# Two-layer macaron trunk: gated FFNs, short convolution, gated recurrence, layer norms

A Trainium2 kernel in Tile, and a series of changes to it. Each change is traced through the code, then its result is given.

The kernel builds a list of weight units and a list of steps for two layers of FFN, mixer and FFN, then walks the steps while keeping up to `LOOK` units emitted ahead. Each unit is loaded by DMA into a `raw` tile and split into a rounded high part, on ScalarE except for the first half of the first unit, and a remainder on VectorE, and `mm_cols` sums three products per block on TensorE. Most intermediate activations live in tag `s` of pool `act` with `NSLOT` slots, and every PSUM result takes one of eight banks of tag `w`. The mixer runs the order in `MIX`: projections, convolutions, gates, `sqrt_all`, the scan in `lru`, and the two output branches. Recorded reads and writes order the engines, and a slot passes to its next tile once every access to the old one is done.

## The reference

~~~python
import math
import jax, jax.numpy as jnp
from jax import lax
import numpy as np
D_MODEL = 1024
BATCH = 1
SEQ = 256
DEPTH = 2
D_CONV = D_MODEL
CONV_GROUPS = 8
SHORT_CONV_K = 3
D_RNN = D_MODEL
RNN_HEADS = 4
RNN_HEAD_DIM = D_RNN // RNN_HEADS
RNN_CONV_K = 4
LRU_C = 8.0
N_BRANCH = 2
D_FF = 2816
D_IN = 3 * D_CONV + 2 * D_RNN + N_BRANCH * D_MODEL
SPLITS = (D_CONV, 2 * D_CONV, 3 * D_CONV, 3 * D_CONV + D_RNN, 3 * D_CONV + 2 * D_RNN)
ALPHA = (2.0 * DEPTH) ** 0.25
BETA = (8.0 * DEPTH) ** -0.25
LN_EPS = 1e-5
kernel_name = "hybrid_shortconv_rglru_macaron_deepnorm"
def layer_norm(x, g, b):
    xf = x.astype(jnp.float32)
    mu = jnp.mean(xf, axis=-1, keepdims=True)
    var = jnp.mean(jnp.square(xf - mu), axis=-1, keepdims=True)
    y = (xf - mu) * lax.rsqrt(var + LN_EPS)
    return (y * g.astype(jnp.float32) + b.astype(jnp.float32)).astype(x.dtype)
def causal_depthwise_conv(x, w, k):
    s = x.shape[1]
    xp = jnp.pad(x, ((0, 0), (k - 1, 0), (0, 0)))
    out = xp[:, 0:s, :] * w[0]
    for i in range(1, k):
        out = out + xp[:, i:i + s, :] * w[i]
    return out
def swiglu(x, w1, w2):
    g, u = jnp.split(x @ w1, 2, axis=-1)
    return (jax.nn.silu(g) * u) @ w2
def rg_lru(x, gate_in, gate_rec, a_param):
    s = x.shape[1]
    log_a = -LRU_C * gate_rec * jax.nn.softplus(-a_param)
    a = jnp.exp(log_a)
    mult = jnp.sqrt(-jnp.expm1(2.0 * log_a))
    is_start = (jnp.arange(s) == 0)[None, :, None]
    mult = jnp.where(is_start, 1.0, mult)
    b = x * gate_in * mult
    def combine(left, right):
        a1, b1 = left
        a2, b2 = right
        return a1 * a2, a2 * b1 + b2
    _, h = lax.associative_scan(combine, (a, b), axis=1)
    return h
def hybrid_mixer(x, w_in, b_merge, sc_w, rc_w, rc_b, rg_w, rg_b, a_param,
                 w_out_conv, w_out_rnn, w_o):
    bsz, s, _ = x.shape
    proj = x @ w_in
    b_gate, c_gate, v, x_r, y_r, g_logits = jnp.split(proj, SPLITS, axis=-1)
    y_a = (b_gate * causal_depthwise_conv(c_gate * v, sc_w, SHORT_CONV_K)) @ w_out_conv
    xc = causal_depthwise_conv(x_r, rc_w, RNN_CONV_K) + rc_b
    xh = xc.reshape(bsz, s, RNN_HEADS, RNN_HEAD_DIM)
    gates = jnp.einsum('bshi,ghij->gbshj', xh, rg_w).reshape(2, bsz, s, D_RNN)
    gates = jax.nn.sigmoid((gates + rg_b[:, None, None, :]).astype(jnp.float32))
    h = rg_lru(xc.astype(jnp.float32), gates[0], gates[1],
               a_param.astype(jnp.float32)).astype(x.dtype)
    y_b = (h * jax.nn.gelu(y_r)) @ w_out_rnn
    g_a, g_b = jnp.split(jax.nn.sigmoid(g_logits + b_merge), 2, axis=-1)
    return (g_a * y_a + g_b * y_b) @ w_o
def setup_inputs(seed: int = 0) -> dict:
    key = jax.random.key(seed)
    ks = jax.random.split(key, 20)
    f32 = jnp.float32
    nrm = lambda k, shape, scale: jax.random.normal(k, shape, f32) * scale
    x = jax.random.normal(ks[0], (BATCH, SEQ, D_MODEL), f32)
    w_in = nrm(ks[1], (DEPTH, D_MODEL, D_IN), D_MODEL ** -0.5)
    b_merge = nrm(ks[2], (DEPTH, N_BRANCH * D_MODEL), 0.1)
    sc_w = nrm(ks[3], (DEPTH, SHORT_CONV_K, D_CONV), SHORT_CONV_K ** -0.5)
    rc_w = nrm(ks[4], (DEPTH, RNN_CONV_K, D_RNN), RNN_CONV_K ** -0.5)
    rc_b = nrm(ks[5], (DEPTH, D_RNN), 0.02)
    rg_w = nrm(ks[6], (DEPTH, 2, RNN_HEADS, RNN_HEAD_DIM, RNN_HEAD_DIM), RNN_HEAD_DIM ** -0.5)
    rg_b = nrm(ks[7], (DEPTH, 2, D_RNN), 0.1)
    u = jax.random.uniform(ks[8], (DEPTH, D_RNN), f32, 0.9, 0.999)
    s_a = u ** (1.0 / LRU_C)
    a_param = jnp.log(s_a) - jnp.log1p(-s_a)
    w_out_conv = nrm(ks[9], (DEPTH, D_CONV, D_MODEL), D_CONV ** -0.5)
    w_out_rnn = nrm(ks[10], (DEPTH, D_RNN, D_MODEL), D_RNN ** -0.5)
    w_o = nrm(ks[11], (DEPTH, D_MODEL, D_MODEL), BETA * D_MODEL ** -0.5)
    ffn_w1 = nrm(ks[12], (DEPTH, 2, D_MODEL, 2 * D_FF), D_MODEL ** -0.5)
    ffn_w2 = nrm(ks[13], (DEPTH, 2, D_FF, D_MODEL), BETA * D_FF ** -0.5)
    ln_g = 1.0 + nrm(ks[14], (DEPTH, 3, D_MODEL), 0.02)
    ln_b = nrm(ks[15], (DEPTH, 3, D_MODEL), 0.02)
    return {"x": x, "w_in": w_in, "b_merge": b_merge, "sc_w": sc_w, "rc_w": rc_w,
            "rc_b": rc_b, "rg_w": rg_w, "rg_b": rg_b, "a_param": a_param,
            "w_out_conv": w_out_conv, "w_out_rnn": w_out_rnn, "w_o": w_o,
            "ffn_w1": ffn_w1, "ffn_w2": ffn_w2, "ln_g": ln_g, "ln_b": ln_b}
def reference(x, w_in, b_merge, sc_w, rc_w, rc_b, rg_w, rg_b, a_param,
              w_out_conv, w_out_rnn, w_o, ffn_w1, ffn_w2, ln_g, ln_b):
    for l in range(DEPTH):
        x = layer_norm(ALPHA * x + 0.5 * swiglu(x, ffn_w1[l, 0], ffn_w2[l, 0]),
                       ln_g[l, 0], ln_b[l, 0])
        mix = hybrid_mixer(x, w_in[l], b_merge[l], sc_w[l], rc_w[l], rc_b[l], rg_w[l],
                           rg_b[l], a_param[l], w_out_conv[l], w_out_rnn[l], w_o[l])
        x = layer_norm(ALPHA * x + mix, ln_g[l, 1], ln_b[l, 1])
        x = layer_norm(ALPHA * x + 0.5 * swiglu(x, ffn_w1[l, 1], ffn_w2[l, 1]),
                       ln_g[l, 2], ln_b[l, 2])
    return x
_drawn_inputs = setup_inputs
def setup_inputs(seed=0):
    import zlib
    import numpy as np
    out = dict(_drawn_inputs(seed))
    spreads = {}
    factors = {'b_merge': 5.035, 'rc_b': 3.927, 'rg_b': 8.0}
    for name, (base, spread) in spreads.items():
        noise = np.random.default_rng([zlib.crc32(name.encode()), seed]).standard_normal(out[name].shape)
        drawn = base * np.exp(spread * noise) if base else spread * noise
        out[name] = __import__('jax').numpy.asarray(drawn.astype(out[name].dtype))
    for name, factor in factors.items():
        out[name] = (out[name] * factor).astype(out[name].dtype)
    return out
~~~

## The kernel

This version passes the check below.

~~~python
import math
from contextlib import ExitStack, nullcontext
import concourse.bass as bass
import concourse.tile as tile
from concourse import mybir
from concourse.masks import make_identity
from concourse._compat import with_exitstack
F32 = mybir.dt.float32
F32R = mybir.dt.float32r
AF = mybir.ActivationFunctionType
ALU = mybir.AluOpType
P = 128
NBUF = 6
NRAW = 3
NSLOT = 15
PAD = 128
OFF = 112
LAG = 3
LOOK = 6
WARM = 8
NFILL = 2
AHEAD = 400
MIX = [
    (t.rstrip("0123"), int(t[-1]) if t[-1].isdigit() else 0)
    for t in (
        "c0 x0 x1 v0 x2 x3 rg0 c1 rg1 b0 v1 rg2 b1 rg3 c2 v2 b2 c3 v3 b3 sqrt lru0 lru1 "
        "wc0 wc1 wc2 lru2 wc3 ga0 ga1 lru3 ga2 ga3 y0 y1 y2 y3 gb2 gb3 gb0 gb1 wr0 wr1 wr2 wr3"
    ).split()
]
class Unit:
    def __init__(self, srcs, shape):
        self.srcs, self.shape, self.off, self.raw = srcs, shape, 0, None
@with_exitstack
def trunk_kernel(
    ctx: ExitStack,
    tc: tile.TileContext,
    x: bass.AP,
    w_in: bass.AP,
    b_merge: bass.AP,
    sc_w: bass.AP,
    rc_w: bass.AP,
    rc_b: bass.AP,
    rg_w: bass.AP,
    rg_b: bass.AP,
    a_param: bass.AP,
    w_out_conv: bass.AP,
    w_out_rnn: bass.AP,
    w_o: bass.AP,
    ffn_w1: bass.AP,
    ffn_w2: bass.AP,
    ln_g: bass.AP,
    ln_b: bass.AP,
    out: bass.AP,
):
    nc = tc.nc
    _, S, D = x.shape
    DEPTH = w_in.shape[0]
    DFF = ffn_w2.shape[2]
    NT = S // P
    KD = D // P
    KF = DFF // P
    NPF = KF // 2
    ALPHA = (2.0 * DEPTH) ** 0.25
    EPS = 1e-5
    GC = math.sqrt(2.0 / math.pi)
    NPAIR = KD // 2
    const = ctx.enter_context(tc.tile_pool(name="const", bufs=1))
    praw = ctx.enter_context(tc.tile_pool(name="praw", bufs=NRAW))
    phi = ctx.enter_context(tc.tile_pool(name="phi", bufs=NBUF))
    plo = ctx.enter_context(tc.tile_pool(name="plo", bufs=NBUF))
    act = ctx.enter_context(tc.tile_pool(name="act", bufs=NSLOT))
    small = ctx.enter_context(tc.tile_pool(name="small", bufs=4))
    pw = ctx.enter_context(tc.tile_pool(name="pw", bufs=8, space=bass.MemoryType.PSUM))
    def slot(name, dt=F32):
        return act.tile([P, 2, S], dt, tag="s", name=name)
    def bank(name):
        return pw.tile([P, 512], F32, tag="w", name=name)
    def f(ap):
        return ap.bitcast(F32)
    ident = const.tile([P, P], F32, name="ident")
    xtok = const.tile([P, NT, D], F32, name="xtok")
    xh = const.tile([P, KD, S], F32R, name="xh")
    xl = const.tile([P, KD, S], F32R, name="xl")
    yh = const.tile([P, KD * S + 128], F32R, name="yh")
    yl = const.tile([P, KD * S + 128], F32R, name="yl")
    gB = const.tile([P, D], F32, name="gB")
    bB = const.tile([P, D], F32, name="bB")
    NV = 13 * KD
    O_BM, O_SC, O_RC, O_RB, O_RG, O_A = 0, 2 * KD, 5 * KD, 9 * KD, 10 * KD, 12 * KD
    vec = const.tile([P, DEPTH, NV], F32, name="vec")
    hbm = const.tile([P, DEPTH, 2 * KD], F32, name="hbm")
    hrg = const.tile([P, DEPTH, 2 * KD], F32, name="hrg")
    sp2 = const.tile([P, DEPTH, KD], F32, name="sp2")
    tiny = const.tile([P, 1], F32, name="tiny")
    mhalf = const.tile([P, 1], F32, name="mhalf")
    def load_x(hh):
        for t in range(NT):
            cols = slice(hh * 512, (hh + 1) * 512)
            nc.sync.dma_start(out=xtok[:, t, cols], in_=x[0, t * P : (t + 1) * P, cols])
    rows = []
    def load_vectors():
        r = slot("rows")[:NV, :, :P]
        for src, o, n in (
            (b_merge, O_BM, 2 * KD),
            (sc_w.rearrange("l k d -> l (k d)"), O_SC, 3 * KD),
            (rc_w.rearrange("l k d -> l (k d)"), O_RC, 4 * KD),
            (rc_b, O_RB, KD),
            (rg_b.rearrange("l k d -> l (k d)"), O_RG, 2 * KD),
            (a_param, O_A, KD),
        ):
            nc.sync.dma_start(out=r[o : o + n], in_=src.rearrange("l (r p) -> r l p", p=P))
        rows.extend(r[:, l, :] for l in range(DEPTH))
    def vectors_pe():
        ps = bank("vps")
        for l in range(DEPTH):
            nc.tensor.transpose(ps[:, l * NV : (l + 1) * NV], rows[l], ident[:NV, :NV])
        nc.scalar.copy(vec.rearrange("p l v -> p (l v)"), ps[:, : DEPTH * NV])
    def vectors_post():
        nc.vector.tensor_scalar_mul(hbm, vec[:, :, O_BM : O_BM + 2 * KD], 0.5)
        nc.vector.tensor_scalar_mul(hrg, vec[:, :, O_RG : O_RG + 2 * KD], 0.5)
        a = vec[:, :, O_A : O_A + KD]
        shp = [P, DEPTH, KD]
        t = {n: const.tile(shp, F32, name=f"sp_{n}") for n in ("na", "e", "base", "d", "q", "acc")}
        nc.vector.scalar_tensor_tensor(t["na"], a, -1.0, a, op0=ALU.mult, op1=ALU.min)
        nc.gpsimd.memset(t["base"], math.e)
        nc.gpsimd.tensor_tensor(t["e"], t["base"], t["na"], op=ALU.pow)
        nc.vector.tensor_scalar_add(t["d"], t["e"], 2.0)
        nc.vector.reciprocal(t["d"], t["d"])
        nc.vector.tensor_mul(t["d"], t["d"], t["e"])
        nc.vector.tensor_mul(t["q"], t["d"], t["d"])
        nc.vector.tensor_scalar_mul(t["acc"], t["q"], 1.0 / 19)
        for n in (17, 15, 13, 11, 9, 7, 5, 3):
            nc.vector.scalar_tensor_tensor(
                t["acc"], t["acc"], 1.0 / n, t["q"], op0=ALU.add, op1=ALU.mult
            )
        nc.vector.scalar_tensor_tensor(t["acc"], t["acc"], 1.0, t["d"], op0=ALU.add, op1=ALU.mult)
        nc.vector.tensor_scalar(t["na"], a, -1.0, 0.0, op0=ALU.mult, op1=ALU.max)
        nc.vector.scalar_tensor_tensor(
            t["na"], t["acc"], 2.0, t["na"], op0=ALU.mult, op1=ALU.add
        )
        nc.vector.tensor_scalar_mul(sp2, t["na"], 2.0)
    units = []
    last_mm = [None]
    gate = [None, 0]
    def unit(srcs, shape):
        units.append(Unit(srcs, shape))
        return units[-1]
    def unit_a(w, c0):
        return unit([(0, w[:, c0 : c0 + 256].rearrange("(k p) c -> p k c", p=P))], (KD, 256))
    def unit_b(w, q):
        return unit([(0, w[q * 256 : (q + 1) * 256, :].rearrange("(k p) c -> p k c", p=P))], (2, D))
    def unit_half(parts, h):
        n = 512 // len(parts)
        srcs = []
        for i, (w, c0) in enumerate(parts):
            s = w[h * 512 : (h + 1) * 512, c0 : c0 + n].rearrange("(k p) c -> p k c", p=P)
            srcs.append((i * n, s))
        u = unit(srcs, (4, 512))
        u.off = OFF
        return u
    def load_unit(u, parts=1):
        u.raw = praw.tile([P, 2048], F32, tag="raw", name="raw")
        u.hi = phi.tile([P, 2048 + PAD], F32R, tag="hi", name="hi")[:, u.off : u.off + 2048]
        u.lo = plo.tile([P, 2048 + PAD], F32R, tag="lo", name="lo")[:, u.off : u.off + 2048]
        view = lambda t: t.rearrange("p (a b) -> p a b", b=u.shape[-1])
        u.h, u.l = view(u.hi), view(u.lo)
        n = u.shape[0] // parts
        for i in range(parts):
            ks = slice(i * n, (i + 1) * n)
            for c0, src in u.srcs:
                u.load = nc.sync.dma_start(out=view(u.raw)[:, ks, c0 : c0 + src.shape[-1]], in_=src[:, ks])
    def high(u, i=0, parts=1, copy=None):
        part = slice(i * 2048 // parts, (i + 1) * 2048 // parts)
        (copy or nc.scalar.copy)(u.hi[:, part], u.raw[:, part])
    def low(u, i=0, parts=1):
        part = slice(i * 2048 // parts, (i + 1) * 2048 // parts)
        with tc.issue_after(gate[0]) if gate[1] else nullcontext():
            nc.vector.tensor_sub(u.lo[:, part], u.raw[:, part], f(u.hi[:, part]))
        gate[1] = max(gate[1] - 1, 0)
    def emit_unit(u):
        if u.raw is None:
            load_unit(u)
        high(u)
        low(u)
    def mm(ps, lhs, rhs, first, last):
        last_mm[0] = nc.tensor.matmul(ps, lhs, rhs, start=first, stop=last).ins
        return last_mm[0]
    def mm_cols(ps, u, c, xs, first=True, last=True):
        for k, ah, al in xs:
            mm(ps, u.h[:, k, c : c + P], ah, first and k == xs[0][0], False)
        for k, ah, al in xs:
            mm(ps, u.h[:, k, c : c + P], al, False, False)
        for k, ah, al in xs:
            mm(ps, u.l[:, k, c : c + P], ah, False, last and k == xs[-1][0])
    def row(t, k, n, shift=0):
        return t[:, shift + k * S : shift + (k + n) * S]
    def split(name, v, j=NPAIR, shift=0):
        if j < NPAIR:
            h, lo = (row(t, 2 * j, 2, shift).rearrange("p (a b) -> p a b", b=S) for t in (yh, yl))
        else:
            h, lo = slot(name + "h", F32R), slot(name + "l", F32R)
        nc.scalar.copy(h, v)
        nc.vector.tensor_sub(lo, v, f(h))
        return h, lo
    steps = []
    def step(pe=None, post=None, free=0, need=()):
        steps.append((pe, post, free, need))
    def x_pairs():
        return [(k, xh[:, k, :], xl[:, k, :]) for k in range(KD)]
    def warm_up(n):
        ps = bank("warm")
        for i in range(n):
            nc.tensor.matmul(ps, warm[:, :P], warm, start=True, stop=True)
    def turn(t, hh):
        ps = bank("xT")
        for i in range(4):
            c = 4 * hh + i
            nc.tensor.transpose(ps[:, i * P : (i + 1) * P], xtok[:, t, c * P : (c + 1) * P], ident)
        v = ps.rearrange("p (k s) -> p k s", s=P)
        dh = xh[:, 4 * hh : 4 * hh + 4, t * P : (t + 1) * P]
        dl = xl[:, 4 * hh : 4 * hh + 4, t * P : (t + 1) * P]
        nc.scalar.copy(dh, v)
        return dl, v, dh
    def rest(dl, v, dh):
        return nc.vector.tensor_sub(dl, v, f(dh))
    def transpose_x(t, hh):
        return rest(*turn(t, hh))
    def load_gb(l, n, behind):
        with tc.issue_after(behind.load.ins):
            nc.sync.dma_start(out=gB, in_=ln_g[l, n : n + 1, :].broadcast_to([P, D]))
            nc.sync.dma_start(out=bB, in_=ln_b[l, n : n + 1, :].broadcast_to([P, D]))
    def layer_norm(t, acc, c, last):
        st = small.tile([P, len(acc), 6], F32, tag="st", name="st")
        mv = small.tile([P, 2], F32, tag="mv", name="mv")
        rs = small.tile([P, 1], F32, tag="rs", name="rs")
        z = xtok[:, t, :]
        for i, (c0, n, ps) in enumerate(acc):
            zc = z[:, c0 : c0 + n]
            nc.vector.scalar_tensor_tensor(zc, ps, c, zc, op0=ALU.mult, op1=ALU.add)
            nc.vector.bn_stats(st[:, i, :], zc)
        nc.vector.bn_aggr(mv, st)
        nc.vector.tensor_scalar_add(rs, mv[:, 1:2], EPS)
        nc.gpsimd.tensor_tensor(rs, rs, mhalf, op=ALU.pow)
        for hh in range(2):
            s_ = slice(hh * 512, (hh + 1) * 512)
            nc.vector.scalar_tensor_tensor(z[:, s_], z[:, s_], mv[:, 0:1], gB[:, s_], op0=ALU.subtract, op1=ALU.mult)
            nc.vector.scalar_tensor_tensor(z[:, s_], z[:, s_], rs, bB[:, s_], op0=ALU.mult, op1=ALU.add)
            if last:
                nc.sync.dma_start(out=out[0, t * P : (t + 1) * P, s_], in_=z[:, s_])
            elif t == 0:
                transpose_x(t, hh)
    def form_b(us, stat, c, l, n, last, between=None):
        Q = len(us)
        cuts = [[(0, 512), (512, 512)] for _ in range(NT)]
        if last:
            cuts[NT - 1] = [(0, 512), (512, 256), (768, 256)]
        acc = {}
        def pe(q, t, i):
            c0, n_ = cuts[t][i]
            if q == 0:
                acc[t, i] = bank("acc")[:, :n_]
            for kk in range(2):
                sh, sl = stat(q, kk, t)
                wh, wl = us[q].h[:, kk, c0 : c0 + n_], us[q].l[:, kk, c0 : c0 + n_]
                mm(acc[t, i], sh, wh, q == 0 and kk == 0, False)
                mm(acc[t, i], sl, wh, False, False)
                mm(acc[t, i], sh, wl, False, q == Q - 1 and kk == 1)
        for q in range(Q - LAG):
            step(lambda q=q: [pe(q, t, i) for t in range(NT) for i in range(len(cuts[t]))],
                 (lambda: load_gb(l, n, us[0])) if q == 0 else None, 1, [us[q]])
            if q == 1 and between:
                step(between)
        for t in range(NT):
            for i in range(len(cuts[t])):
                for q in range(Q - LAG, Q):
                    free = int(last and t == NT - 1 and i == len(cuts[t]) - 1)
                    step(lambda q=q, t=t, i=i: pe(q, t, i), None, free, [us[q]])
            def norm(t=t):
                with tc.high_priority(offset=AHEAD):
                    layer_norm(t, [(*cuts[t][i], acc[t, i]) for i in range(len(cuts[t]))], c, last)
            step(None, norm)
    def filler(us, post, tokens_first):
        ps, behind = {}, [None]
        nb = len(us) // 2
        def pe(t, b, h, lo_=0, hi_=3):
            if h == 0 and lo_ == 0:
                ps[t, b] = bank("fill")
            u, p_, o = us[2 * b + h], ps[t, b], t * P
            ks = [4 * h + kk for kk in range(4)]
            for n, (x_, w_) in list(enumerate(((xh, u.h), (xl, u.h), (xh, u.l))))[lo_:hi_]:
                for kk, k in enumerate(ks):
                    ins = mm(p_, x_[:, k, o : o + P], w_[:, kk, :], n == 0 and k == 0, n == 2 and k == KD - 1)
            behind[0] = ins
        def turn_second():
            with tc.high_priority(offset=AHEAD), tc.issue_after(behind[0]):
                transpose_x(1, 0)
                gate[:] = [transpose_x(1, 1).ins, LAG]
        def opening():
            for t in range(NT):
                ps[t, 0] = bank("fill")
            def go(h, i, act, w, last=False):
                for t in range(NT):
                    for kk in (2 * i, 2 * i + 1):
                        k = 4 * h + kk
                        first = act is xh and w is us[0].h and k == 0
                        mm(ps[t, 0], act[:, k, t * P : (t + 1) * P], w[:, kk, :], first, last and k == KD - 1)
            with tc.manual_schedule(engines={nc.tensor.engine, nc.scalar.engine, nc.vector.engine}):
                warm_up(WARM)
                xs = [turn(t, 0) for t in range(NT)]
                warm_up(WARM // 2 - 1)
                rest(*xs[0])
                for h in range(2):
                    u = us[h]
                    for i in range(2):
                        high(u, i, 2, nc.vector.tensor_copy if h + i == 0 else None)
                        go(h, i, xh, u.h)
                        if h + i == 0:
                            rest(*xs[1])
                        if (h, i) == (0, 1):
                            xs = [turn(t, 1) for t in range(NT)]
                        if h == 1 and i == 0:
                            for x_ in xs:
                                rest(*x_)
                        low(u, i, 2)
                        go(h, i, xl, u.h)
                        go(h, i, xh, u.l, last=True)
        order = [(t, b, h) for t in range(NT) for b in range(nb) for h in range(2)]
        if not tokens_first:
            step(opening, lambda: [post(t, 0, ps[t, 0]) for t in range(NT)], 2, us[:2])
            order = [(t, b, h) for b in range(1, nb) for h in range(2) for t in range(NT)]
        for i, (t, b, h) in enumerate(order):
            if tokens_first and i == len(order) // 2 - 1:
                step(lambda t=t, b=b, h=h: pe(t, b, h, 0, 2))
                step(turn_second, None, LAG)
                step(lambda t=t, b=b, h=h: pe(t, b, h, 2, 3), lambda t=t, b=b: post(t, b, ps[t, b]), 0, [us[2 * b + h]])
                continue
            step(lambda t=t, b=b, h=h: pe(t, b, h), (lambda t=t, b=b: post(t, b, ps[t, b])) if h == 1 else None,
                 int(t == 1), [us[2 * b + h]])
        step(None, lambda: nc.scalar.mul(xtok, xtok, ALPHA))
    def ffn(l, i, n, last):
        w1, w2 = ffn_w1[l, i], ffn_w2[l, i]
        hs = {}
        opens = (l, i) == (0, 0)
        nfill = NFILL if opens else 1
        fill = [unit_half([(w1, 256 * b), (w1, DFF + 256 * b)], h) for b in range(nfill) for h in range(2)]
        ga, up = {}, {}
        for j in range(nfill, NPF):
            ga[j] = unit_a(w1, 256 * j)
            up[j] = unit_a(w1, DFF + 256 * j)
        qs = list(range(nfill, NPF - LAG)) + list(range(nfill)) + list(range(NPF - LAG, NPF))
        us = [unit_b(w2, q) for q in qs]
        def swish(g, u, shape, name):
            v = slot(name)
            o = v.rearrange("p a b -> p (a b)")[:, : shape]
            nc.scalar.activation(o, g, AF.Tanh, scale=0.5)
            nc.vector.scalar_tensor_tensor(o, o, 1.0, g, op0=ALU.add, op1=ALU.mult)
            nc.vector.tensor_mul(o, o, u)
            return v
        tok = {}
        def post_fill(t, b, ps):
            tok[t, b] = swish(ps[:, 0:256], ps[:, 256:512], 256, "hf")
        filler(fill, post_fill, not opens)
        def fill_transposes(b):
            ps = bank("hT")
            h, lo = slot("h0h", F32R), slot("h0l", F32R)
            for t in range(NT):
                v = tok[t, b].rearrange("p a b -> p (a b)")
                for c in range(2):
                    with tc.issue_after(last_mm[0]):
                        nc.tensor.transpose(
                            ps[:, c * S + t * P : c * S + (t + 1) * P], v[:, c * P : (c + 1) * P], ident
                        )
            p3 = ps.rearrange("p (c s) -> p c s", s=S)
            nc.scalar.copy(h, p3)
            nc.vector.tensor_sub(lo, p3, f(h))
            hs[b] = h, lo
        banks = {}
        def pe(j, which, u):
            b = bank("gu")
            banks[j, which] = b
            for c in range(2):
                mm_cols(b[:, c * S : (c + 1) * S], u, c * P, x_pairs())
        def post(j):
            v = swish(banks[j, 0], banks[j, 1], 512, "hv")
            hs[j] = split("h", v, j - 5 if 5 <= j < 9 else NPAIR, 16)
        for j in range(nfill, NPF):
            step(lambda j=j: pe(j, 0, ga[j]), None, 1, [ga[j]])
            step(lambda j=j: pe(j, 1, up[j]), lambda j=j: post(j), 1, [up[j]])
        def first_blocks():
            for b in range(nfill):
                fill_transposes(b)
        form_b(us, lambda q, kk, t: [v[:, kk, t * P : (t + 1) * P] for v in hs[qs[q]]], 0.25, l, n, last, first_blocks)
    def mixer(l, n):
        w = w_in[l]
        fill = [unit_half([(w, 6 * D)], h) for h in range(2)]
        cols = {"c": (w, D), "v": (w, 2 * D), "b": (w, 0), "x": (w, 3 * D), "y": (w, 4 * D), "ga": (w, 5 * D), "gb": (w, 6 * D),
                "wc": (w_out_conv[l], 0), "wr": (w_out_rnn[l], 0)}
        U = {}
        for key, j in MIX:
            if key in cols and (key, j) not in (("gb", 0), ("gb", 1)):
                U[key, j] = unit_a(cols[key][0], cols[key][1] + 256 * j)
            elif (key, j) == ("rg", 0):
                for g in range(2):
                    U["rg", g] = unit(
                        [(0, rg_w[l, g].rearrange("h (i p) j -> p (h i) j", p=P))], (2 * NPAIR, 256)
                    )
        us = [unit_b(w_o[l], q) for q in range(NPAIR)]
        V = lambda o, c: vec[:, l, o + c : o + c + 1]
        T = {}
        B = {}
        def post_fill(t, b, ps):
            T["gt", t] = slot("gt").rearrange("p a b -> p (a b)")
            nc.scalar.copy(T["gt", t], ps)
        filler(fill, post_fill, True)
        def gb_transposes(j):
            B["gb", j] = bank("gb")
            for c in range(2):
                for t in range(NT):
                    o = (j % 2) * 256 + c * P
                    with tc.issue_after(last_mm[0]):
                        nc.tensor.transpose(
                            B["gb", j][:, c * S + t * P : c * S + (t + 1) * P], T["gt", t][:, o : o + P], ident
                        )
        def proj(key, j):
            b = bank(key)
            B[key, j] = b
            for c in range(2):
                mm_cols(b[:, c * S : (c + 1) * S], U[key, j], c * P, x_pairs())
        def ch(b, c):
            return b[:, c * S : (c + 1) * S]
        def post_x(j):
            ps, xc = B["x", j], slot("xc")
            for c in range(2):
                g = 2 * j + c
                nc.scalar.activation(
                    xc[:, c, :], ch(ps, c), AF.Identity, scale=V(O_RC + 3 * KD, g), bias=V(O_RB, g)
                )
                for d in (1, 2, 3):
                    nc.vector.scalar_tensor_tensor(
                        xc[:, c, d:], ch(ps, c)[:, : S - d], V(O_RC + (3 - d) * KD, g), xc[:, c, d:],
                        op0=ALU.mult, op1=ALU.add,
                    )
            T["xc", j] = xc
            with tc.high_priority(offset=AHEAD):
                T["xs", j] = split("xc", xc, j)
        def post_c(j):
            T["cs", j] = slot("cs")
            nc.scalar.copy(T["cs", j].rearrange("p a b -> p (a b)"), B["c", j])
        def post_v(j):
            cv, o = T["cs", j], slot("cvc")
            flat = cv.rearrange("p a b -> p (a b)")
            nc.vector.tensor_mul(flat, flat, B["v", j])
            for c in range(2):
                g = 2 * j + c
                nc.scalar.activation(o[:, c, :], cv[:, c, :], AF.Copy, scale=V(O_SC + 2 * KD, g))
                for d in (1, 2):
                    nc.vector.scalar_tensor_tensor(
                        o[:, c, d:], cv[:, c, : S - d], V(O_SC + (2 - d) * KD, g), o[:, c, d:],
                        op0=ALU.mult, op1=ALU.add,
                    )
            T["cvc", j] = o
        def post_b(j):
            o = T["cvc", j].rearrange("p a b -> p (a b)")
            nc.vector.tensor_mul(o, o, B["b", j])
            T["yc", j] = split("yc", T["cvc", j], j)
        def rg(g, hd):
            b = bank("rg")
            B["rg", g] = b
            h, lo = T["xs", hd]
            for c in range(2):
                mm_cols(ch(b, c), U["rg", g], c * P, [(2 * hd + i, h[:, i, :], lo[:, i, :]) for i in range(2)])
        def post_rg(hd):
            ti, s = slot("ti"), slot("s")
            for c in range(2):
                ck = 2 * hd + c
                nc.scalar.activation(
                    ti[:, c, :], ch(B["rg", 0], c), AF.Tanh, scale=0.5, bias=hrg[:, l, ck : ck + 1]
                )
            for c in range(2):
                ck = 2 * hd + c
                nc.scalar.activation(
                    s[:, c, :], ch(B["rg", 1], c), AF.Tanh, scale=0.5, bias=hrg[:, l, KD + ck : KD + ck + 1]
                )
            for c in range(2):
                ck = 2 * hd + c
                sp = sp2[:, l, ck : ck + 1]
                nc.scalar.activation(s[:, c, :], s[:, c, :], AF.Tanh, scale=sp, bias=sp)
            xc = T["xc", hd]
            nc.vector.scalar_tensor_tensor(xc, ti, 1.0, xc, op0=ALU.add, op1=ALU.mult)
            T["s", hd] = s
        def sqrt_all():
            for hd in range(NPAIR):
                T["y", hd] = slot("y")
                nc.scalar.activation(T["y", hd], T["s", hd], AF.Sqrt, bias=tiny)
        def lru(hd):
            s, q, e = T["s", hd], T["y", hd], T["xc", hd]
            d = slot("d")
            nc.vector.scalar_tensor_tensor(d, s, 1.0, q, op0=ALU.add, op1=ALU.mult)
            nc.scalar.activation(q, q, AF.Square)
            nc.vector.reciprocal(d, d)
            nc.vector.tensor_add(q, q, s)
            nc.vector.tensor_mul(q, q, d)
            nc.scalar.activation(d, q, AF.Square)
            nc.vector.scalar_tensor_tensor(d, s, 1.0, d, op0=ALU.add, op1=ALU.mult)
            nc.scalar.activation(d, d, AF.Copy, scale=-0.5, bias=1.0)
            nc.vector.tensor_mul(q, q, e)
            nc.vector.tensor_copy(q[:, :, 0:1], e[:, :, 0:1])
            for c in range(2):
                nc.vector.tensor_tensor_scan(s[:, c, :], d[:, c, :], q[:, c, :], 0.0, op0=ALU.mult, op1=ALU.add)
            T["h", hd] = s
        def post_y(j):
            ps, v = B["y", j], slot("gv")
            o = v.rearrange("p a b -> p (a b)")
            nc.scalar.activation(o, ps, AF.Square)
            nc.scalar.activation(o, o, AF.Copy, scale=0.044715, bias=1.0)
            nc.vector.tensor_mul(o, o, ps)
            nc.scalar.activation(o, o, AF.Tanh, scale=GC)
            nc.vector.scalar_tensor_tensor(o, o, 1.0, ps, op0=ALU.add, op1=ALU.mult)
            nc.vector.tensor_mul(v, v, T["h", j])
            T["yr", j] = split("yr", v, j)
        def gate(key, j, o):
            t = slot(key)
            for c in range(2):
                ck = o + 2 * j + c
                nc.scalar.activation(
                    t[:, c, :], ch(B[key, j], c), AF.Tanh, scale=0.5, bias=hbm[:, l, ck : ck + 1]
                )
            T[key, j] = t
        def out_proj(key, src, j):
            b = bank(key)
            B[key, j] = b
            xs = [(k, row(yh, k, 1), row(yl, k, 1)) for k in range(KD)]
            for c in range(2):
                for part in (xs,) if src == "yc" else (xs[: KD - 2], xs[KD - 2 :]):
                    mm_cols(ch(b, c), U[key, j], c * P, part, part[0][0] == 0, part[-1][0] == KD - 1)
        def post_wc(j):
            T["ya", j] = slot("ya")
            nc.scalar.copy(T["ya", j].rearrange("p a b -> p (a b)"), B["wc", j])
        def post_ga(j):
            gate("ga", j, 0)
            y = T["ya", j]
            nc.vector.scalar_tensor_tensor(y, T["ga", j], 1.0, y, op0=ALU.add, op1=ALU.mult)
        def post_gb(j):
            gate("gb", j, KD)
        def post_wr(j):
            m = T["gb", j]
            t = m.rearrange("p a b -> p (a b)")
            nc.vector.scalar_tensor_tensor(t, t, 1.0, B["wr", j], op0=ALU.add, op1=ALU.mult)
            nc.vector.scalar_tensor_tensor(m, m, 0.25, T["ya", j], op0=ALU.mult, op1=ALU.add)
            T["m", j] = split("m", m)
        post = {"x": post_x, "c": post_c, "v": post_v, "b": post_b, "rg": post_rg, "y": post_y, "wc": post_wc,
                "ga": post_ga, "gb": post_gb, "wr": post_wr}
        for key, j in MIX:
            after = lambda key=key, j=j: post[key](j)
            if key == "sqrt":
                step(None, sqrt_all)
            elif key == "lru":
                step(None, lambda j=j: lru(j))
            elif key == "gb" and j < 2:
                step(lambda j=j: gb_transposes(j), after)
            elif key == "rg":
                step(lambda j=j: (rg(0, j), rg(1, j)), after, 2 * int(j == NPAIR - 1), [U["rg", 0], U["rg", 1]])
            elif key in ("wc", "wr"):
                src = {"wc": "yc", "wr": "yr"}[key]
                step(lambda key=key, j=j, src=src: out_proj(key, src, j), after, 1, [U[key, j]])
            else:
                step(lambda key=key, j=j: proj(key, j), after, 1, [U[key, j]])
        form_b(us, lambda q, kk, t: [v[:, kk, t * P : (t + 1) * P] for v in T["m", q]], 0.5, l, n, False)
    for l in range(DEPTH):
        ffn(l, 0, 0, False)
        mixer(l, 1)
        ffn(l, 1, 2, l == DEPTH - 1)
    nc.scalar.preload_act_table(AF.Tanh)
    make_identity(nc, ident)
    warm = act.tile([P, 2 * S], F32R, tag="s", name="warm")
    nc.vector.memset(f(warm), 1.0)
    nc.vector.memset(tiny, 1e-30)
    nc.vector.memset(mhalf, -0.5)
    for hh in range(2):
        load_x(hh)
        load_unit(units[hh], 2)
    load_unit(units[2])
    with tc.issue_after(units[1].load.ins):
        load_vectors()
    done, freed = 2, 0
    for i, (pe, post, free, need) in enumerate(steps):
        while i and done < min(len(units), freed + LOOK):
            emit_unit(units[done])
            done += 1
        if pe:
            pe()
        if post:
            post()
        freed += free
        if i == 2:
            vectors_pe()
            vectors_post()
_INS = ["x", "w_in", "b_merge", "sc_w", "rc_w", "rc_b", "rg_w", "rg_b", "a_param",
        "w_out_conv", "w_out_rnn", "w_o", "ffn_w1", "ffn_w2", "ln_g", "ln_b"]
_OUTS = [((1, 256, 1024), "float32")]
def kernel(**inputs):
    import numpy as _np
    import concourse.bacc as _bacc
    import concourse.tile as _tile
    from concourse import mybir as _mybir
    from concourse.bass_utils import run_bass_kernel_spmd as _run
    nc = _bacc.Bacc("TRN2", target_bir_lowering=False, num_devices=1)
    arrays, args = {}, []
    for name in _INS:
        a = _np.ascontiguousarray(inputs[name])
        arrays[f"in_{name}_dram"] = a
        args.append(nc.dram_tensor(f"in_{name}_dram", a.shape, _mybir.dt.from_np(a.dtype), kind="ExternalInput").ap())
    for i, (shape, dtype) in enumerate(_OUTS):
        dt = _mybir.dt.from_np(_np.dtype(dtype))
        args.append(nc.dram_tensor(f"out_{i}_dram", shape, dt, kind="ExternalOutput").ap())
    with _tile.TileContext(nc) as tc:
        trunk_kernel(tc, *args)
    r = _run(nc, [arrays], core_ids=[0])
    got = tuple(r.results[0][f"out_{i}_dram"] for i in range(len(_OUTS)))
    return got[0]
~~~

## The check

Each version is built for the chip and then run in the instruction-level simulator with its race detector on. The run must end, and the outputs must be finite and agree with the reference within bounds. A version can fail by a data race (a PSUM bank conflict among them), a semaphore race, a deadlock, NaN or inf, wrong values, a read of memory that it has not written, or a refusal by the build. The simulator fills memory that was never written with NaN and refuses most reads of bytes that still belong to an earlier tile. Tile gives a tile its slot at its first write; tiles of one tag take their slots in the order in which the code first writes them, while other ready work may be reordered; a deadlock over slots is found when the kernel is built.

## Change 1, to the kernel above

~~~diff
--- before.py
+++ after.py
@@ -29,7 +29,7 @@
 ]
 class Unit:
     def __init__(self, srcs, shape):
-        self.srcs, self.shape, self.off, self.raw = srcs, shape, 0, None
+        self.srcs, self.shape, self.off = srcs, shape, 0
 @with_exitstack
 def trunk_kernel(
     ctx: ExitStack,
@@ -178,8 +178,7 @@
             nc.vector.tensor_sub(u.lo[:, part], u.raw[:, part], f(u.hi[:, part]))
         gate[1] = max(gate[1] - 1, 0)
     def emit_unit(u):
-        if u.raw is None:
-            load_unit(u)
+        load_unit(u)
         high(u)
         low(u)
     def mm(ps, lhs, rhs, first, last):
@@ -579,14 +578,14 @@
     for hh in range(2):
         load_x(hh)
         load_unit(units[hh], 2)
-    load_unit(units[2])
-    with tc.issue_after(units[1].load.ins):
-        load_vectors()
     done, freed = 2, 0
     for i, (pe, post, free, need) in enumerate(steps):
         while i and done < min(len(units), freed + LOOK):
             emit_unit(units[done])
             done += 1
+            if done == 4:
+                with tc.high_priority(offset=AHEAD), tc.issue_after(units[3].load.ins):
+                    load_vectors()
         if pe:
             pe()
         if post:
~~~

The change drops the early load of `units[2]`, always loads in `emit_unit`, and moves `load_vectors` into the step loop at raised priority, behind the load of `units[3]`. Two things are to be checked: whether `load_vectors` has filled `rows` by the time `vectors_pe` reads it, and whether each unit is loaded exactly once before `high` and `low` read `u.raw`.

The first step is `opening`, and at `i` = 0 the test `while i and` emits nothing. That step adds 2 to `freed`, so at `i` = 1 the bound is 2 + 6 = 8 and units 2 to 7 are emitted. `done` becomes 4 after `units[3]`, whose `load` is set by then, and `load_vectors` fills `rows` there; `vectors_pe` is called at `i == 2`. The six loads write 16 + 24 + 32 + 8 + 16 + 8 = 104 partitions, which is `NV`, and the recorded read after write makes the transposes wait for them. Their tile is the fourth of 15 in tag `s`, after `warm` and two `hf`. `units[3]` takes the `raw` slot of `units[0]`, released inside `opening`, so the issue edge closes no circle.

Units 0 and 1 are loaded by `load_unit(units[hh], 2)`, and `opening` splits them itself. `done` starts at 2, so `emit_unit` meets each later unit once, and `load_unit` sets `u.raw` ahead of `high` and `low`. Each unit has exactly one load.

Verdict: it passes the check.

Result: the version passed the check.

## Change 2, to the kernel above

~~~diff
--- before.py
+++ after.py
@@ -579,14 +579,13 @@
     for hh in range(2):
         load_x(hh)
         load_unit(units[hh], 2)
-    load_unit(units[2])
-    with tc.issue_after(units[1].load.ins):
-        load_vectors()
     done, freed = 2, 0
     for i, (pe, post, free, need) in enumerate(steps):
         while i and done < min(len(units), freed + LOOK):
             emit_unit(units[done])
             done += 1
+            if done == 4:
+                load_vectors()
         if pe:
             pe()
         if post:
~~~

The change removes the early `load_unit(units[2])` and calls `load_vectors` inside the step loop once four units are emitted, with no explicit issue order or priority. Two things are to be checked: whether the slot that `rows` takes under tag `s` comes free without waiting on later work, and whether the vector loads are ordered before the transposes in `vectors_pe`.

The tile `slot("rows")` is first written at `i` = 1, when `done` reaches 4. Before it, tag `s` has seen `warm` and the two `hf` tiles that the post of step 0 writes, so it is the fourth tile of 15 slots and needs no release. The `hf` tiles come from banks that `opening` fills out of `xh`, `xl` and units 0 and 1, none of which depends on the vectors. The slot is free without later work.

`load_vectors` appends both entries of `rows` at `i` = 1, and `vectors_pe` reads them at `i == 2`. The six loads cover all 104 partitions that the transposes read. The write and the read meet on the same tile, so each transpose waits for the loads wherever they stand in the sync queue; the Trainium skill's page "DMA: Bandwidth & Descriptors" says the full count of 16 means all data has landed. `units[2].raw` is still `None`, so `emit_unit` loads that unit ahead of `high` and `low`.

Verdict: it passes the check.

Result: the version passed the check.

## Change 3, on top of change 1

~~~diff
--- before.py
+++ after.py
@@ -11,10 +11,10 @@
 ALU = mybir.AluOpType
 P = 128
 NBUF = 6
-NRAW = 3
-NSLOT = 15
-PAD = 128
-OFF = 112
+NRAW = 4
+NSLOT = 14
+PAD = 0
+OFF = 0
 LAG = 3
 LOOK = 6
 WARM = 8
~~~

The change raises `NRAW` to 4, lowers `NSLOT` to 14, and sets `PAD` and `OFF` to zero. Two things are to be checked: whether 14 slots of tag `s` cover the tiles live from `sqrt_all` to the first write of `d` in `lru`, and whether the `u.hi` and `u.lo` views stay inside their tiles for every unit, `unit_half` included.

When `sqrt_all` ends, two `gt` tiles from `post_fill` still await `gb_transposes`, `post_rg` has left four `s`, `post_x` four `xc`, and four `y` have just been written. That is 2 + 4 + 4 + 4 = 14, all of `NSLOT`. `lru(0)` next writes `d`, the fifteenth. Its own `s`, `q` and `e` are last used after that write, and the other heads' tiles are used by later `lru` calls, whose `d` comes behind this one in the tag.

The `gt` pair cannot go either. `post_wc` writes `ya` and `gate` writes its tile, both in tag `s` behind `d`, so the banks of `wc0` to `wc3` and `ga0` to `ga3` stay occupied, 8 of 8. `y0` needs a ninth bank, and `gb0` and `gb1` take theirs after it. So `d` waits for `gt`, `gt` for a bank, and the banks for slots behind `d`.

The views hold: each tile has 2048 columns, and `u.off` is 0 for `unit_half` too, giving `0:2048`.

Verdict: it deadlocks.

Result: the version deadlocked.

~~~text
DeadlockException: Deadlock detected!
Tile d_3042 (needed by I-3043, InstTensorScalarPtr from kernel.py::497) is waiting for a slot of tag 's' of pool 'act' (bufs=14); all of that tag's slots are held by gt_1864, gt_1897, s_2317, s_2409, s_2565, s_2658, xc_2012, xc_2078, xc_2207, xc_2273, y_3034, y_3036, y_3038, y_3040.
Tile y_3558 (needed by I-3559, InstMatmult from kernel.py::185) is waiting for a slot of tag 'w' of pool 'pw' (bufs=8); all of that tag's slots are held by ga_3309, ga_3368, ga_3440, ga_3499, wc_3068, wc_3125, wc_3182, wc_3252.
Tile hi_3617 (needed by I-3620, InstTensorCopy from kernel.py::174) is waiting for a slot of tag 'hi' (without tag= or offset=, a tile's tag is its name) of pool 'phi' (bufs=6); all of that tag's slots are held by hi_3234, hi_3304, hi_3363, hi_3422, hi_3494, hi_3553.
[cut]
~~~

## Change 4, on top of change 1

~~~diff
--- before.py
+++ after.py
@@ -492,10 +492,10 @@
                 T["y", hd] = slot("y")
                 nc.scalar.activation(T["y", hd], T["s", hd], AF.Sqrt, bias=tiny)
         def lru(hd):
-            s, q, e = T["s", hd], T["y", hd], T["xc", hd]
-            d = slot("d")
-            nc.vector.scalar_tensor_tensor(d, s, 1.0, q, op0=ALU.add, op1=ALU.mult)
-            nc.scalar.activation(q, q, AF.Square)
+            s, y, e = T["s", hd], T["y", hd], T["xc", hd]
+            d, q, a = slot("d"), slot("q"), slot("a")
+            nc.scalar.activation(q, y, AF.Square)
+            nc.vector.scalar_tensor_tensor(d, s, 1.0, y, op0=ALU.add, op1=ALU.mult)
             nc.vector.reciprocal(d, d)
             nc.vector.tensor_add(q, q, s)
             nc.vector.tensor_mul(q, q, d)
~~~

The change makes `lru` write the square of `y` into a new tile `q` instead of in place, reorders the first two operations, and names a tile `a` that nothing writes. Two things are to be checked: whether `d` computes from the same `s` and square-root values as before, and whether tag `s` has a slot for both `q` and `d` before `y` is released.

`y` holds the square root and no longer gets overwritten: `nc.scalar.activation(q, y, AF.Square)` only reads it, and the next line forms `d` from `s` and `y`. Neither source changes between the two lines, so `d` gets the same values as in the version it starts from.

On entry to `lru(0)`, tag `s` holds 2 `gt`, 4 `s`, 4 `xc` and 4 `y`, which is 14 of 15. The tile `a` is never written and takes no slot. `q` is written first and takes the fifteenth; `d` needs a sixteenth. The first `y` has a second reader, the very instruction that writes `d`, so it stays. `s`, `q` and `xc` have uses further down, and the other heads wait for `lru` calls behind this `d`.

`gt` is released by `gb_transposes` for `gb0` and `gb1`. The 8 banks are full with `wc0` to `wc3` and `ga0` to `ga3`, whose posts need `ya` and `ga` slots behind `d`; `y0` waits for a ninth and the `gb` banks follow. Nothing can move.

Verdict: it deadlocks.

Result: the version deadlocked.

~~~text
DeadlockException: Deadlock detected!
Tile d_3042 (needed by I-3046, InstTensorScalarPtr from kernel.py::498) is waiting for a slot of tag 's' of pool 'act' (bufs=15); all of that tag's slots are held by gt_1864, gt_1897, q_3043, s_2317, s_2409, s_2565, s_2658, xc_2012, xc_2078, xc_2207, xc_2273, y_3034, y_3036, y_3038, y_3040.
Tile y_3566 (needed by I-3567, InstMatmult from kernel.py::185) is waiting for a slot of tag 'w' of pool 'pw' (bufs=8); all of that tag's slots are held by ga_3315, ga_3374, ga_3448, ga_3507, wc_3072, wc_3129, wc_3186, wc_3258.
Tile hi_3625 (needed by I-3628, InstTensorCopy from kernel.py::174) is waiting for a slot of tag 'hi' (without tag= or offset=, a tile's tag is its name) of pool 'phi' (bufs=6); all of that tag's slots are held by hi_3238, hi_3310, hi_3369, hi_3428, hi_3502, hi_3561.
[cut]
~~~

## Change 5, on top of change 1

~~~diff
--- before.py
+++ after.py
@@ -11,10 +11,10 @@
 ALU = mybir.AluOpType
 P = 128
 NBUF = 6
-NRAW = 3
-NSLOT = 15
-PAD = 128
-OFF = 112
+NRAW = 4
+NSLOT = 14
+PAD = 0
+OFF = 0
 LAG = 3
 LOOK = 6
 WARM = 8
@@ -23,7 +23,7 @@
 MIX = [
     (t.rstrip("0123"), int(t[-1]) if t[-1].isdigit() else 0)
     for t in (
-        "c0 x0 x1 v0 x2 x3 rg0 c1 rg1 b0 v1 rg2 b1 rg3 c2 v2 b2 c3 v3 b3 sqrt lru0 lru1 "
+        "c0 x0 x1 v0 x2 x3 rg0 c1 rg1 b0 v1 rg2 b1 rg3 sqrt c2 v2 b2 c3 v3 b3 lru0 lru1 "
         "wc0 wc1 wc2 lru2 wc3 ga0 ga1 lru3 ga2 ga3 y0 y1 y2 y3 gb2 gb3 gb0 gb1 wr0 wr1 wr2 wr3"
     ).split()
 ]
@@ -492,21 +492,21 @@
                 T["y", hd] = slot("y")
                 nc.scalar.activation(T["y", hd], T["s", hd], AF.Sqrt, bias=tiny)
         def lru(hd):
-            s, q, e = T["s", hd], T["y", hd], T["xc", hd]
-            d = slot("d")
-            nc.vector.scalar_tensor_tensor(d, s, 1.0, q, op0=ALU.add, op1=ALU.mult)
-            nc.scalar.activation(q, q, AF.Square)
+            s, y, e = T["s", hd], T["y", hd], T["xc", hd]
+            d, q, a = slot("d"), slot("q"), slot("a")
+            nc.scalar.activation(q, y, AF.Square)
+            nc.vector.scalar_tensor_tensor(d, s, 1.0, y, op0=ALU.add, op1=ALU.mult)
             nc.vector.reciprocal(d, d)
             nc.vector.tensor_add(q, q, s)
             nc.vector.tensor_mul(q, q, d)
-            nc.scalar.activation(d, q, AF.Square)
-            nc.vector.scalar_tensor_tensor(d, s, 1.0, d, op0=ALU.add, op1=ALU.mult)
-            nc.scalar.activation(d, d, AF.Copy, scale=-0.5, bias=1.0)
+            nc.scalar.activation(a, q, AF.Square)
+            nc.vector.scalar_tensor_tensor(a, s, 1.0, a, op0=ALU.add, op1=ALU.mult)
+            nc.scalar.activation(a, a, AF.Copy, scale=-0.5, bias=1.0)
             nc.vector.tensor_mul(q, q, e)
             nc.vector.tensor_copy(q[:, :, 0:1], e[:, :, 0:1])
             for c in range(2):
-                nc.vector.tensor_tensor_scan(s[:, c, :], d[:, c, :], q[:, c, :], 0.0, op0=ALU.mult, op1=ALU.add)
-            T["h", hd] = s
+                nc.vector.tensor_tensor_scan(d[:, c, :], a[:, c, :], q[:, c, :], 0.0, op0=ALU.mult, op1=ALU.add)
+            T["h", hd] = d
         def post_y(j):
             ps, v = B["y", j], slot("gv")
             o = v.rearrange("p a b -> p (a b)")
~~~

The change sets `NRAW` to 4, `NSLOT` to 14 and `PAD` and `OFF` to zero, moves `sqrt` before `c2`, and gives `lru` separate tiles `d`, `q` and `a`. Two things are to be checked: whether `post_y` reads the finished scan through `T["h", j]`, and whether 14 slots of tag `s` suffice for the tiles live between `sqrt_all` and the last `lru`.

`tensor_tensor_scan` writes both halves of `d`, and `T["h", hd] = d` hands that tile on. `post_y` reads `T["h", j]` in `nc.vector.tensor_mul(v, v, T["h", j])`, and the recorded read after write puts it behind both scans, so it would see finished values.

`sqrt_all` runs with 2 `gt`, 4 `s` and 4 `xc` live and adds 4 `y`: 14 tiles, all of `NSLOT`. `sqrt` now precedes `c2`, so `post_c(2)` needs a fifteenth slot for `cs`. `s`, `xc` and `y` are released only in `lru`, whose tiles come behind `cs` in the tag. `gt` is released only by the transposes of `gb0` and `gb1`.

No bank is left for those. `c2` cannot be copied out, and `v2`, `b2`, `c3`, `v3`, `b3` all need `cs` or tiles after it. With `wc0` and `wc1`, whose `ya` slots are also behind, that is 8 of 8; `wc2` needs a ninth, and the `gb` banks follow it. A second fault, `q`, `d` and `a` in `lru` over the same 14 tiles, lies behind `cs` and is never reached.

Verdict: it deadlocks.

Result: the version deadlocked.

~~~text
DeadlockException: Deadlock detected!
Tile cs_2735 (needed by I-2736, InstTensorCopy from kernel.py::447) is waiting for a slot of tag 's' of pool 'act' (bufs=14); all of that tag's slots are held by gt_1864, gt_1897, s_2317, s_2409, s_2565, s_2658, xc_2012, xc_2078, xc_2207, xc_2273, y_2678, y_2680, y_2682, y_2684.
Tile hi_3124 (needed by I-3127, InstTensorCopy from kernel.py::174) is waiting for a slot of tag 'hi' (without tag= or offset=, a tile's tag is its name) of pool 'phi' (bufs=6); all of that tag's slots are held by hi_2738, hi_2801, hi_2859, hi_2916, hi_2979, hi_3037.
Tile wc_3186 (needed by I-3187, InstMatmult from kernel.py::185) is waiting for a slot of tag 'w' of pool 'pw' (bufs=8); all of that tag's slots are held by b_2806, b_2984, c_2686, c_2864, v_2743, v_2921, wc_3072, wc_3129.
[cut]
~~~
